# A change to a kernel

A Trainium2 kernel in Tile for eight cores. Each change is traced through the code before it is run; then its result is given, and at the end why.

## The inputs

From the reference program:

~~~python
D_MODEL = 1024
BATCH = 1
SEQ = 2048
DEPTH = 1
CTX_LEN = 256
GRID_W = 64
RET_HEADS = 4
RET_DK = 128
RET_DV = 128
RET_CHUNK = 128
RET_W = RET_HEADS * RET_DV
RET_SCALE = RET_DK ** -0.5
ATT_HEADS = 8
ATT_KV_HEADS = 2
ATT_GROUP = ATT_HEADS // ATT_KV_HEADS
ATT_HD = 64
ATT_W = ATT_HEADS * ATT_HD
ATT_SCALE = ATT_HD ** -0.5
Q_BLOCK = 128
MIX_W = RET_W + ATT_W
D_FF = 4 * D_MODEL
ROPE_BASE = 10000.0
EPS = 1e-6
RQ_OFF = 0
RK_OFF = RQ_OFF + RET_HEADS * RET_DK
RV_OFF = RK_OFF + RET_HEADS * RET_DK
RG_OFF = RV_OFF + RET_W
AQ_OFF = RG_OFF + RET_W
AK_OFF = AQ_OFF + ATT_W
AV_OFF = AK_OFF + ATT_KV_HEADS * ATT_HD
D_IN = AV_OFF + ATT_KV_HEADS * ATT_HD
SPLIT_IDX = [RK_OFF, RV_OFF, RG_OFF, AQ_OFF, AK_OFF, AV_OFF]
kernel_name = "hybrid_retention_gqa_dit_layer"
_drawn_inputs = setup_float32
def setup_float32(seed: int = 0) -> dict:
    key = jax.random.key(0)
    ks = jax.random.split(key, 17)
    f32 = jnp.float32
    nrm = lambda k, shape, s: jax.random.normal(k, shape, f32) * s
    base_rate = -(5.0 + jnp.arange(RET_HEADS, dtype=f32)) * np.float32(np.log(2.0))
    return {
        "x": nrm(ks[0], (BATCH, SEQ, D_MODEL), 1.0),
        "c": nrm(ks[1], (BATCH, D_MODEL), 1.0),
        "ctx": nrm(ks[2], (BATCH, CTX_LEN, D_MODEL), 1.0),
        "c_ctx": nrm(ks[3], (D_MODEL,), 1.0),
        "w_mod": nrm(ks[4], (DEPTH, D_MODEL, 6 * D_MODEL), 0.01),
        "b_mod": nrm(ks[5], (DEPTH, 6 * D_MODEL), 0.02),
        "norm1_g": 1.0 + nrm(ks[6], (DEPTH, D_MODEL), 0.02),
        "norm2_g": 1.0 + nrm(ks[7], (DEPTH, D_MODEL), 0.02),
        "w_in": nrm(ks[8], (DEPTH, D_MODEL, D_IN), D_MODEL ** -0.5),
        "w_out": nrm(ks[9], (DEPTH, MIX_W, D_MODEL), MIX_W ** -0.5),
        "ret_log_rate": base_rate[None, None, :] + nrm(ks[10], (DEPTH, 2, RET_HEADS), 0.05),
        "ret_gn_g": 1.0 + nrm(ks[11], (DEPTH, RET_W), 0.02),
        "q_norm_g": 1.0 + nrm(ks[12], (DEPTH, ATT_HD), 0.02),
        "k_norm_g": 1.0 + nrm(ks[13], (DEPTH, ATT_HD), 0.02),
        "w_ff1": nrm(ks[14], (DEPTH, D_MODEL, D_FF), D_MODEL ** -0.5),
        "w_ff2": nrm(ks[15], (DEPTH, D_FF, D_MODEL), D_FF ** -0.5),
        "final_norm_g": 1.0 + nrm(ks[16], (D_MODEL,), 0.02),
    }
def setup_float32(seed=0):
    import zlib
    import numpy as np
    out = dict(_drawn_inputs(seed))
    spreads = {}
    factors = {'ctx': 4.538,
     'c_ctx': 7.475,
     'norm1_g': 8.0,
     'norm2_g': 8.0,
     'ret_gn_g': 8.0,
     'q_norm_g': 8.0,
     'k_norm_g': 8.0,
     'final_norm_g': 2.86}
    for name, (base, spread) in spreads.items():
        noise = np.random.default_rng([zlib.crc32(name.encode()), seed]).standard_normal(out[name].shape)
        drawn = base * np.exp(spread * noise) if base else spread * noise
        out[name] = jnp.asarray(drawn.astype(out[name].dtype))
    for name, factor in factors.items():
        out[name] = (out[name] * factor).astype(out[name].dtype)
    return out
def setup_inputs():
    return {k: jnp.asarray(v).astype(jnp.bfloat16) for k, v in setup_float32(0).items()}
~~~

## The kernel

This version passes the check below. Parts that the changes do not touch are left out, as marked.

~~~python
import ml_dtypes
import numpy as np
import concourse.bass as bass
from concourse.libnrt import PhysicalAddress, get_dma_mask_from_physical, logical_to_physical_core_id
import concourse.tile as tile
from concourse import mybir
F = mybir.dt.float32
B = mybir.dt.bfloat16
AF = mybir.ActivationFunctionType
ALU = mybir.AluOpType
AX = mybir.AxisListType
GROUPS = [list(range(8))]
D = 1024
# ... lines 14 to 17 left out
def bc(ap, dim, n):
    shape = list(ap.shape)
    shape[dim] = n
    return ap.broadcast_to(shape)
# ... lines 22 to 29 left out
def _tables():
# ... lines 31 to 39 left out
    rope = np.concatenate(
# ... lines 41 to 44 left out
    ctxpos = np.stack([255 - pos, pos], -1).astype(f32)
# ... lines 46 to 54 left out
    reln = np.maximum(j + 128 - i, 0).astype(f32)
    const = np.concatenate([wpos.reshape(128, 4), qpos.reshape(128, 512), relp, reln], -1
    ).astype(ml_dtypes.bfloat16)
    return rope, ctxpos, const
def kernel(tc, ins, outs):
    nc = tc.nc
    rope_np, ctxpos_np, const_np = _tables()
# ... lines 62 to 68 stand in the diff
    class InOrder:
        def __init__(self, eng):
            self.eng, self.on, self.last = eng, False, None
        def put(self, m):
            if self.on and self.last is not None:
                tc.add_manual_dep(m.ins, self.last.ins.name, ORDER, reason="order")
            self.last = m
            return m
        def __getattr__(self, name):
            f = getattr(self.eng, name)
            if name not in ORDERED:
                return f
# ... lines 81 to 87 stand in the diff
    sb = es.enter_context(tc.tile_pool(name="sb", bufs=1))
    ph = es.enter_context(tc.tile_pool(name="ph", bufs=1))
    ps = es.enter_context(tc.tile_pool(name="ps", bufs=1, space=bass.MemoryType.PSUM))
    dr = es.enter_context(tc.tile_pool(name="dr", bufs=1, space=bass.MemoryType.DRAM))
    def T(shape, dt, name, tag=None, bufs=1):
        return sb.tile(shape, dt, name=name, tag=tag or name, bufs=bufs)
    class Region:
        def __init__(self, pool, base):
            self.pool, self.top, self.at, self.turn = pool, base, {}, {}
        def __call__(self, shape, dt, name, tag=None, bufs=1, size=None):
            tag = tag or name
            if tag not in self.at:
                n = size or int(np.prod(shape[1:])) * (4 if dt == F else 2)
                n = (n + 31) // 32 * 32
                self.at[tag] = [self.top + i * n for i in range(bufs)]
                self.top += n * bufs
                self.turn[tag] = 0
            o = self.at[tag][self.turn[tag] % len(self.at[tag])]
            self.turn[tag] += 1
            return self.pool.tile(list(shape), dt, name=f"{name}_{self.turn[tag]}", tag=f"{tag}_{name}_{self.turn[tag]}", bufs=1, offset=o)
    EARLY_BYTES = 43232
    TE = Region(ph, 0)
    TA = Region(ph, EARLY_BYTES)
    def PA(dt=F, shape=(128, 2, 512)):
        return ps.tile(list(shape), dt, name="pa", tag="pa", bufs=2)
    def PB(dt=F, shape=(128, 512)):
        return ps.tile(list(shape), dt, name="pb", tag="pb", bufs=2)
    turn = {"n": 0, "both": True}
    def PC(dt=F, shape=(128, 512)):
# ... lines 117 to 126 stand in the diff
    def soon(f):
        if stepping[0]:
            waiting.append(f)
        else:
            f()
    cc_in = TE([128, 2], B, "cc_in")
    sp.dma_start(out=cc_in[:, 0:1], in_=ins["c"][:, :].rearrange("o p -> p o"))
    sp.dma_start(out=cc_in[:, 1:2], in_=ins["c_ctx"][:].unsqueeze(1))
    wm = [TE([128, 2048], B, f"wm{i}", tag="wm", bufs=2) for i in range(3)]
    bulk(wm[0][:], ins["w_mod"][0, :, 0:2048])
    x = T([128, 2, D], B, "x")
    for t in range(2):
        bulk(x[:, t, :], ins["x"][0, t * 128:(t + 1) * 128, :])
    cx = TE([32, D], B, "cx", tag="rb", size=4096)
    act.dma_start(out=cx[:], in_=ins["ctx"][0])
    rows = TE([64, 128], B, "rows")
# ... lines 143 to 151 stand in the diff
    pool.dma_start(out=gk[:], in_=bc(ins["k_norm_g"][:, :], 0, 128))
    gq = TE([128, 64], B, "gq")
    pool.dma_start(out=gq[:], in_=bc(ins["q_norm_g"][:, :], 0, 128))
    rope = TE([128, 2, 256], F, "rope")
    ctxpos = TE([128, 2], F, "ctxpos")
    rate_o = TE([128, 1], B, "rate_o")
    const = TE([128, 1028], B, "const")
    wpos = const[:, 0:4].rearrange("p (t d) -> p t d", t=2)
    qpos = const[:, 4:516].rearrange("p (d i) -> p d i", d=2)
# ... lines 161 to 183 stand in the diff
        load_win(0, 512)
        load_win(1536, 2048)
    gn = TE([128, 512], B, "gn")
    fg = T([128, D], B, "fg")
    ident = T([128, 128], B, "ident")
    pool.memset(ident[:], 0.0)
    pool.affine_select(out=ident[:], in_=ident[:], compare_op=ALU.not_equal, fill=1.0, base=0, pattern=[[-1, 128]], channel_multiplier=1)
# ... lines 191 to 197 left out
    pool.tensor_scalar(ident_s[:], ident[:], RET_SCALE, None, op0=ALU.mult)
    one = T([128, 1], F, "one")
    vec.memset(one[:], 1.0)
    def rstd(dst, ss, scale):
        act.activation(dst, ss, AF.Ln, scale=scale, bias=eps[0:dst.shape[0], :])
        act.activation(dst, dst, AF.Exp, scale=-0.5)
    KA = [TA([128, 18, 128], B, f"ka{g}") for g in range(2)]
# ... lines 205 to 223 stand in the diff
    with tc.collective(replica_groups=GROUPS, shared_outs=[mod1g[:]], sems=1) as cc:
# ... lines 225 to 239 stand in the diff
    xn = TE([128, 2, D], B, "xn", tag="ra")
    cxn = TE([32, D], B, "cxn", tag="q2", size=4096)
    for t in range(2):
        vec.tensor_scalar(xn[:, t, :], x[:, t, :], rs1[:, t:t + 1], None, op0=ALU.mult)
    vec.tensor_scalar(cxn[:], cx[:], rs1[0:32, 2:3], None, op0=ALU.mult)
    bt_ps = PC()
# ... lines 246 to 275 stand in the diff
    def after_h(ins_, which):
        tc.add_manual_dep(ins_.ins, h_last[which].ins.name, ORDER, reason="later")
    rC, rS = rope[:, :, 0:128], rope[:, :, 128:256]
    aC, aS = arope[:, :, 0:64], arope[:, :, 64:128]
    gqs = TE([128, 64], F, "gqs")
    pool.tensor_scalar(gqs[:], gq[:], ATT_SCALE, None, op0=ALU.mult)
# ... lines 282 to 287 left out
    for (cd, sd, g) in ((kC, kS, gkf), (qC, qS, gqs)):
        pool.tensor_tensor(cd[:], aC, bc(g[:].unsqueeze(1), 1, 2), op=ALU.mult)
        for hf in range(2):
            pool.tensor_tensor(sd[:, :, hf * 32:hf * 32 + 32], aS[:, :, hf * 32:hf * 32 + 32],
                               bc(g[:, 32 - hf * 32:64 - hf * 32].unsqueeze(1), 1, 2), op=ALU.mult)
    def proj(c0, n, dst_view):
        for t in range(2):
            for k in range(8):
                pe.matmul(dst_view(t), hT[:, k, t * 128:(t + 1) * 128], w_in[:, k, c0:c0 + n], start=(k == 0), stop=(k == 7))
    def proj_ctx(c0, n, dst):
        for k in range(8):
            pe.matmul(dst, hT[:, k, 256:288], w_in[:, k, c0:c0 + n], start=(k == 0), stop=(k == 7))
    kvp = PA()
    proj(2560, 256, lambda t: kvp[:, t, 0:256])
    ckv = PB()
    proj_ctx(2560, 256, ckv[0:32, 0:256])
    snd = TA([128, 548], B, "snd")
# ... lines 305 to 307 left out
    sqk = TE([128, 3, 128], F, "sqk", tag="ra")
# ... lines 309 to 312 left out
    vec.tensor_reduce(ssk[:], sqk[:].rearrange("p t (h d) -> p (t h) d", h=2), axis=AX.X, op=ALU.add)
# ... lines 314 to 316 left out
    k1 = TE([128, 2, 2, 64], F, "k1", tag="rb")
    k2 = TE([128, 2, 2, 64], F, "k2", tag="q2")
    vec.tensor_tensor(k1[:], kview, bc(kC[:].unsqueeze(2), 2, 2), op=ALU.mult)
    for hf in range(2):
        vec.tensor_tensor(k2[:, :, :, hf * 32:hf * 32 + 32], kview[:, :, :, 32 - hf * 32:64 - hf * 32],
                          bc(kS[:, :, hf * 32:hf * 32 + 32].unsqueeze(2), 2, 2), op=ALU.mult)
    vec.tensor_tensor(k1[:], k1[:], k2[:], op=ALU.add)
    kr = TE([128, 2, 2, 64], B, "kr")
    vec.tensor_tensor(kr[:], k1[:], bc(rsk[:, 0:2, :].unsqueeze(3), 3, 64), op=ALU.mult)
    kc1 = TE([32, 2, 64], F, "kc1")
    vec.tensor_tensor(kc1[:], ckv[0:32, 0:128].rearrange("p (h d) -> p h d", h=2), bc(gkf[0:32, :].unsqueeze(1), 1, 2), op=ALU.mult)
    kcr = TE([32, 2, 64], B, "kcr")
    vec.tensor_tensor(kcr[:], kc1[:], bc(rsk[0:32, 2, :].unsqueeze(2), 2, 64), op=ALU.mult)
    for t in range(2):
        act.activation(snd[:, 256 + 130 * t:386 + 130 * t].rearrange("p (g c) -> p g c", g=2)[:, :, 0:64],
                       kvp[:, t, 128:256].rearrange("p (g c) -> p g c", g=2), AF.Copy)
    act.activation(vcs[:].rearrange("p (g c) -> p g c", g=2)[:, :, 0:64],
                   ckv[0:32, 128:256].rearrange("p (g c) -> p g c", g=2), AF.Copy)
    kt_ps = PC(B, (128, 288))
    for t in range(2):
        pe.transpose(kt_ps[:, t * 128:(t + 1) * 128], kr[:, t].rearrange("p h d -> p (h d)"), ident[:])
# ... lines 338 to 342 left out
    with tc.collective(replica_groups=GROUPS, shared_outs=[kvg[:], vcg[:]], sems=2) as cc:
        i1 = cc.remote_dma_broadcast_einops(kvg[:], snd[:], remote_sem=cc.sems[0], repeat="R p f -> S p R f")
        i2 = cc.remote_dma_broadcast_einops(vcg[:], vcs[:], remote_sem=cc.sems[1], repeat="R (j p) c -> S (R p) j c", sizes=dict(j=2))
        cc.wait_inc(cc.sems[0], i1, acquire=[kvg[:]])
        cc.wait_inc(cc.sems[1], i2, acquire=[vcg[:]])
# ... lines 348 to 386 left out
    def q_rope(t, eng):
# ... lines 388 to 391 left out
        if eng is pool:
            act.activation(f[:].rearrange("p h d -> p (h d)"), aqp[:, t], AF.Copy)
            src = f[:]
        else:
            src = aqp[:, t].rearrange("p (h d) -> p h d", h=8)
# ... lines 397 to 402 left out
    def q_pairs(t):
        tp = PC(B, (128, 4, 128))
# ... lines 405 to 416 left out
    def rope_ret(eng, src, e, b, dst):
        first = None
        for t in range(2):
            for hf in range(2):
                m = eng.tensor_tensor(b[:, t, :, hf * 64:hf * 64 + 64], src[:, t, :, 64 - hf * 64:128 - hf * 64],
                                  bc(rS[:, t, hf * 64:hf * 64 + 64].unsqueeze(1), 1, 4), op=ALU.mult)
                first = first or m
            eng.tensor_tensor(e[:, t], src[:, t], bc(rC[:, t].unsqueeze(1), 1, 4), op=ALU.mult)
            eng.tensor_tensor(dst[:, t], e[:, t], b[:, t], op=ALU.add)
        return first
    def tr_ret(src, dst, hp):
        tp = PC(B, (128, 2, 256))
        for hh in range(2):
            for t in range(2):
                pe.transpose(tp[:, hh, t * 128:(t + 1) * 128], src[:, t, hp * 2 + hh, :], ident[:])
        soon(lambda: act.activation(dst[:, hp * 2:hp * 2 + 2, :], tp[:], AF.Copy))
    rkp = PA()
    proj(512, 512, lambda t: rkp[:, t, :])
    rk = TA([128, 2, 4, 128], B, "rk")
    rks = TE([128, 2, 4, 128], F, "rks", tag="rb")
    rkb = TE([128, 2, 4, 128], F, "rkb", tag="q2")
    rope_ret(vec, rkp[:].rearrange("p t (h d) -> p t h d", h=4), rks, rkb, rk)
    crp = PB(F, (128, 2, 128))
    for v_ in range(2):
        for k in range(8):
            for h in range(4):
                c0 = 512 + 512 * v_ + 128 * h
                pe.matmul(crp[32 * h:32 * h + 32, v_, :], hT[:, k, 256:288], w_in[:, k, c0:c0 + 128],
                          start=(v_ == 0 and k == 0), stop=(k == 7), skip_group_check=True)
    crk = TE([128, 128], B, "crk")
    act.activation(crk[:], crp[:, 0, :], AF.Copy, scale=RET_SCALE)
# ... lines 448 to 450 left out
    rvp = PA()
    proj(1024, 512, lambda t: rvp[:, t, :])
    rv = TA([128, 2, 4, 128], B, "rv")
    act.activation(rv[:].rearrange("p t h d -> p t (h d)"), rvp[:], AF.Copy)
    m2s = T([128, 32], F, "m2s")
    A2 = T([128, 8], F, "A2")
    m2 = PC()
    for ch in range(32):
        pe.matmul(m2[:, ch:ch + 1], wm[1 + ch // 16][:, ch % 16 * 128:(ch % 16 + 1) * 128], cact[:, 0:1], start=True, stop=True)
# ... lines 460 to 462 left out
    with tc.collective(replica_groups=GROUPS, shared_outs=[mod2g[:]], sems=1) as cc:
        inc = cc.remote_dma_broadcast_einops(mod2g[:], mod2[:], remote_sem=cc.sems[0], repeat="R p f -> S p R f")
        cc.wait_inc(cc.sems[0], inc, acquire=[mod2g[:]])
    vec.tensor_reduce(m2s[:], mod2g[:].rearrange("p r f -> p f r"), axis=AX.X, op=ALU.add)
    vec.tensor_tensor(m2s[:], m2s[:], bT[:, 16:48], op=ALU.add)
    vec.tensor_scalar(A2[:], m2s[:, 16:24], 1.0, None, op0=ALU.add)
    vec.tensor_tensor(A2[:], A2[:], bT[:, 56:64], op=ALU.mult)
    g16 = T([128, 2, 8], B, "g16")
    for gi in range(2):
        vec.tensor_copy(g16[:, gi, :], m2s[:, 24 * gi:24 * gi + 8])
    rvw = T([128, 2, 4, 2, 128], B, "rvw", tag="x2")
    for d_ in range(2):
        pool.tensor_tensor(rvw[:, 1, :, d_, :], rv[:, 1], bc(wdecb[:, 1, d_, :].unsqueeze(2), 2, 128), op=ALU.mult)
    for h in range(4):
        for d_ in range(2):
            act.activation(rvw[:, 0, h, d_, :], rv[:, 0, h, :], AF.Copy, scale=wdecs[:, 0, d_, h:h + 1])
    q_rope(1, pool)
    w_out = T([128, 8, D], B, "w_out", tag="w_out")
    wo_src = ins["w_out"][0].rearrange("(k p) n -> p k n", p=128)
# ... lines 482 to 487 stand in the diff
        n0 = len(chain)
        for i in range(8):
            bulk(w1["a"][:, :, i * 256:(i + 1) * 256], w1_src[:, :, i * 256:(i + 1) * 256])
        tc.add_manual_dep(chain[n0].ins, scan_of["last"].ins.name, SYNC, reason="pace")
    def load_w1b():
        w1["b"] = ph.tile([128, 8, 2048], B, name="w1b", tag="w1b", bufs=1, offset=0)
        for i in range(8):
            bulk(w1["b"][:, :, i * 256:(i + 1) * 256], w1_src[:, :, 2048 + i * 256:2048 + (i + 1) * 256])
# ... lines 496 to 507 left out
    def scan_chunk(n_):
        u, c = n_ // 5, n_ % 5
        t, i = u // 4, u % 4
        if c == 0:
            mx_of[u] = TA([128, 2, 5], F, "mx", bufs=3)
        n = 512 if c < 4 else 256
        S = PA()
# ... lines 515 to 522 left out
    def scan_end(u):
# ... lines 524 to 526 left out
        tp = PB(B, (128, 2, 128))
        for g in range(2):
            pe.transpose(tp[0:65, g, :], qav[:, g], ident[:])
        act.activation(QA_of[u][0:65], tp[0:65], AF.Copy)
    def soft_bank(u, b):
        QA = QA_of[u]
        ST = PB(F, (128, 2, 2, 128))
# ... lines 534 to 536 left out
        P = TA([128, 2, 2, 128], B, "P", tag="P", bufs=4)
# ... lines 538 to 546 left out
    def soft_end(u):
        t, i = u // 4, u % 4
        O = O_of[0][:, u % 3]
        rl = TA([128, 2], F, "rl", tag="rl", bufs=2)
        vec.reciprocal(rl[:], O[:, :, 64:65].rearrange("p a b -> p (a b)"))
        vec.tensor_tensor(mix[t][:, 512:1024].rearrange("p (k i d) -> p i k d", k=2, i=4)[:, i], O[:, :, 0:64],
                          bc(rl[:].unsqueeze(2), 2, 64), op=ALU.mult)
    pend, O_of = [], []
    def flush():
        u, b = pend.pop(0)
        soft_pv(u, b)
        if b == 8:
            soft_end(u)
    ssend = T([128, 8, 2, 128], B, "ssend", tag="tmp")
    srecv = TA([128, 8, 2, 128], B, "srecv")
    def state_mm(h):
        sp_ps = PB(F, (128, 2, 2, 128))
        for t in range(2):
            pe.matmul(sp_ps[:, 0], rk[:, t, h, :], rvw[:, t, h], start=(t == 0), stop=(t == 1))
        pe.matmul(sp_ps[:, 1], crk[32 * h:32 * h + 32, :], crvw[32 * h:32 * h + 32], start=False, stop=True, skip_group_check=True)
        for d_ in range(2):
            scan_of["sent"] = act.activation(ssend[:, d_ * 4 + h], sp_ps[:, :, d_, :], AF.Copy)
    def state_send():
        with tc.collective(replica_groups=GROUPS, shared_outs=[srecv[:]], sems=1) as cc:
# ... lines 571 to 576 stand in the diff
    late_ps = {}
    def late_proj(what, t, k0, k1):
        c0 = 0 if what == "q" else 1536
        if k0 == 0:
            late_ps[what, t] = PC()
        rp = late_ps[what, t]
        for k in range(k0, k1):
            pe.matmul(rp[:], hT[:, k, t * 128:(t + 1) * 128], w_in[:, k, c0:c0 + 512], start=(k == 0), stop=(k == 7))
        if k1 == 8:
            if what == "q":
                act.activation(rqs[:, t].rearrange("p h d -> p (h d)"), rp[:], AF.Copy)
            else:
                vec.tensor_scalar(gate[t][:], rp[:], -80.0, None, op0=ALU.max)
# ... lines 590 to 596 stand in the diff
        else:
            sg = sg_of[t]
            act.activation(sg[:], sg[:], AF.Exp, scale=-1.0)
            pool.tensor_tensor(sg[:], sg[:], gate[t][:], op=ALU.mult)
            pool.tensor_tensor(gate[t][:], sg[:], gn[:], op=ALU.mult)
# ... lines 602 to 625 stand in the diff
    sT = TA([128, 4, 2, 256], B, "sT")
    def head_scores(h):
        sc = PC(F, (128, 2, 256))
        for jt in range(2):
            pe.matmul(sc[:, jt, :], rkT[:, h, jt * 128:(jt + 1) * 128], rqT[:, h, :], start=(jt == 0), stop=True, skip_group_check=True)
        vec.tensor_tensor(sT[:, h], sc[:], Dm[:, h, :].rearrange("p (j i) -> p j i", j=2), op=ALU.mult)
    qd_of = {}
    def q_decay(d_):
        if d_ == 0:
            qd_of[0] = TA([128, 2, 4, 256], B, "qd", tag="srecv")
        qd = qd_of[0]
        pool.tensor_tensor(qd[:, d_], rqT[:], dqs[d_][:], op=ALU.mult)
# ... lines 638 to 644 stand in the diff
            qd = qd_of[0]
            for h in range(4):
                for jt in range(2):
                    pe.matmul(ro[:, h, :], sT[:, h, jt, t * 128:(t + 1) * 128], rv[:, jt, h, :], start=(h == 0 and jt == 0), stop=False, skip_group_check=True)
                for d_ in range(2):
                    pe.matmul(ro[:, h, :], qd[:, d_, h, t * 128:(t + 1) * 128], frecv[:, d_ * 4 + h, :], start=False, stop=(d_ == 1), skip_group_check=True)
            for h in range(4):
                vec.bn_stats(st_[:, h, :], ro[:, h, :])
# ... lines 653 to 655 left out
        ro, mv = ro_of[t]
        if part == 1:
            rg_ = TA([128, 4], F, "rg_", tag="rg_", bufs=2)
            nb_ = TA([128, 4], F, "nb_", tag="nb_", bufs=2)
            ro_of[t, 1] = rg_, nb_
            act.activation(rg_[:], mv[:, :, 1:2].rearrange("p a b -> p (a b)"), AF.Ln, bias=eps[:])
            act.activation(rg_[:], rg_[:], AF.Exp, scale=-0.5)
# ... lines 663 to 665 left out
        if part == 2:
            ro_of[t, 2] = TA([128, 4, 128], B, "rn", tag="rq")
        rn = ro_of[t, 2]
        for h in (2 * part - 4, 2 * part - 3):
            act.activation(rn[:, h, :], ro[:, h, :], AF.Identity, scale=rg_[:, h:h + 1], bias=nb_[:, h:h + 1])
        if part == 3:
# ... lines 672 to 674 left out
    op_ = [None, None]
    h2T = [T([128, 8, 128], B, "h2T0"), None]
# ... lines 677 to 679 left out
    xn2 = x
    def out_a(t):
        mixT[t] = T([128, 8, 128], B, f"mixT{t}", tag="mixT" if t else "mixT0")
        mp = PC(B, (128, 8, 128))
        for k in range(8):
            pe.transpose(mp[:, k, :], mix[t][:, k * 128:(k + 1) * 128], ident[:])
        vec.tensor_copy(mixT[t][:], mp[:])
    def out_b(t, hf, bank, k0=0, k1=8):
        if k0 == 0:
            if hf == 0:
                x2[t] = T([128, D], F, f"x2_{t}", tag="x2" if t else "tmp")
            op_[t] = bank()
        op = op_[t]
        for k in range(k0, k1):
            pe.matmul(op[:], mixT[t][:, k, :], w_out[:, k, hf * 512:(hf + 1) * 512], start=(k == 0), stop=(k == 7))
        if k1 == 8:
            sl = slice(hf * 512, hf * 512 + 512)
            vec.tensor_tensor(x2[t][:, sl], op[:], gb[:, 0, sl], op=ALU.mult)
            vec.tensor_tensor(x2[t][:, sl], x2[t][:, sl], x[:, t, sl], op=ALU.add)
    def out_c(t, part):
        if part < 2:
            sl = slice(part * 512, part * 512 + 512)
            act.activation(junk[:, sl], x2[t][:, sl], AF.Square, accum_out=sh2[:, 2 * t + part:2 * t + part + 1])
            return
        if part == 2:
            vec.tensor_tensor(ss2[:, t:t + 1], sh2[:, 2 * t:2 * t + 1], sh2[:, 2 * t + 1:2 * t + 2], op=ALU.add)
            rstd(rs2[:, t:t + 1], ss2[:, t:t + 1], 1.0 / D)
            vec.tensor_scalar(xn2[:, t, :], x2[t][:], rs2[:, t:t + 1], None, op0=ALU.mult)
# ... lines 708 to 719 stand in the diff
    aT = [None, None]
    ff_ps = {}
    def ffn1(t, q4, bank, u0=0, u1=4):
        if q4 == 0 and u0 == 0:
            aT[t] = T([128, 32, 128], B, "aT1", tag="w_out") if t else ph.tile([128, 32, 128], B, name="aT0", tag="aT0", bufs=1, offset=32768)
        if u0 == 0:
            ff_ps[t] = bank(F, (128, 4, 128))
        fp = ff_ps[t]
        for u in range(u0, u1):
            f = q4 * 4 + u
            for k in range(8):
                pe.matmul(fp[:, u, :], w1["a" if f < 16 else "b"][:, k, f % 16 * 128:(f % 16 + 1) * 128], h2T[t][:, k, :],
                          start=(u == 0 and k == 0), stop=(k == 7), skip_group_check=True)
# ... lines 733 to 741 stand in the diff
        def spread():
            act.activation(grow[:], g_ps[0:16, 0:128], AF.Copy)
            sp.dma_start(out=gdr[:], in_=grow[:])
            sp.dma_start(out=gb[:].rearrange("p a d -> p (a d)"), in_=bc(gdr[:].rearrange("a d -> (a d)").unsqueeze(0), 0, 128))
            load_w1a()
        soon(spread)
# ... lines 748 to 754 stand in the diff
    late_proj("q", 0, 0, 4)
    scan_chunk(2)
    for h in range(4):
        state_mm(h)
    state_send()
    key_copy(0)
    late_proj("q", 0, 4, 8)
    scan_chunk(3)
    late_proj("q", 1, 0, 3)
    scan_chunk(4)
    key_copy(1)
    late_proj("q", 1, 3, 6)
# ... lines 767 to 813 stand in the diff
        soft_bank(u, b)
# ... lines 815 to 822 stand in the diff
        if b == 7 and u < 7:
            scan_end(u + 1)
        for f in fill.pop(st, []):
            f()
    stepping[0] = False
    while waiting:
# ... lines 829 to 851 stand in the diff
    for i in range(8):
        bulk(w2a[:, 2 * i:2 * i + 2, :], w2_src[:, 2 * i:2 * i + 2, :])
    turn["both"] = True
    for q4 in range(8):
        ffn1(1, q4, PB)
    for i in range(8):
        bulk(w2b[:, 2 * i:2 * i + 2, :], w2_src[:, 16 + 2 * i:18 + 2 * i, :])
# ... lines 859 to 862 left out
    def gather(n_, src):
        dst = yg[n_]
        with tc.collective(replica_groups=GROUPS, shared_outs=[dst[:]], sems=1, stream=f"rows{n_}") as cc:
            for arm in tc.SwitchCoreId([mybir.EngineType.Pool], n=128):
# ... lines 867 to 869 left out
                if r:
                    pa_ = PhysicalAddress.from_phys(to, node_id=arm.node_id_4)
                    cc.remote_dma(dst[:, r], src, remote_sem=cc.sems[0], pid=pa_.pnc, routing_id=pa_.rid,
                                  dma_engine_mask=get_dma_mask_from_physical(arm.pa.phys, to))
                else:
                    cc.wait_entry_barrier(synchronizes=[dst[:]])
                    n = sum(get_dma_mask_from_physical(logical_to_physical_core_id(chip + q, arm.node_id_4), to).bit_count() for q in range(1, 8))
                    cc.wait_inc(cc.sems[0], n, acquire=[dst[:]])
# ... lines 878 to 881 left out
    fo = PA()
# ... lines 883 to 888 left out
    for hf in range(2):
        sl = slice(hf * 512, hf * 512 + 512)
        vec.tensor_tensor(tmp[:, sl], fo[:, hf, :], gb[:, 1, sl], op=ALU.mult)
        vec.tensor_tensor(x2[0][:, sl], tmp[:, sl], x2[0][:, sl], op=ALU.add)
        act.activation(junk[:, sl], x2[0][:, sl], AF.Square, accum_out=sq[:, hf:hf + 1])
    vec.tensor_tensor(ss3[:], sq[:, 0:1], sq[:, 1:2], op=ALU.add)
    rstd(rs3[:], ss3[:], 1.0 / D)
    vec.scalar_tensor_tensor(y0[:], x2[0][:], rs3[:], fg[:], op0=ALU.mult, op1=ALU.mult)
    gather(0, y0[:])
    sp.dma_start(out=out_v[0, :, 0], in_=y0[:])
    act.dma_start(out=out_v[0, :, 1:4], in_=yg[0][:, 1:4])
    sp.dma_start(out=out_v[0, :, 4:8], in_=yg[0][:, 4:8])
    out_h = out[0].rearrange("(r t q p) (h c) -> t q h p r c", t=2, q=2, p=64, h=2)
    pairs = T([128, 128], F, "pairs")
    for hf in range(2):
        vec.tensor_tensor(pairs[:, hf * 64:hf * 64 + 64], ident[:, 0:64], ident[:, 64:128], op=ALU.add)
# ... lines 905 to 907 left out
    for hf in range(2):
# ... lines 909 to 911 left out
        pool.tensor_copy(rows2[pr, 1, :], fg[pr, cs])
        for q in range(2):
            sp.dma_start(out=x2p[pr, q, :], in_=x2[1][q * 64:q * 64 + 64, cs])
    fos = [PB() for _ in range(2)]
    def piece_mm(q, f0, f1):
        for f in range(f0, f1):
            for hf in range(2):
                m = pe.matmul(fos[q][hf * 64:hf * 64 + 64, :], aT[1][:, f, q * 64:q * 64 + 64],
                              (w2a if f < 16 else w2b)[:, f % 16, hf * 512:(hf + 1) * 512], start=(f == 0), stop=(f == 31), skip_group_check=True)
        return m
    def piece_out(q, after):
# ... lines 923 to 926 left out
        vec.tensor_tensor(x2p[:, q, :], tq[:], x2p[:, q, :], op=ALU.add)
        act.activation(junk[:, 0:512], x2p[:, q, :], AF.Square, accum_out=sq[:])
        sps = PC()
        m = pe.matmul(sps[:, 0:1], pairs[:], sq[:], start=True, stop=True)
        tc.add_manual_dep(m.ins, after.ins.name, ORDER, reason="order")
        rstd(rq_[:], sps[:, 0:1], 1.0 / D)
        vec.scalar_tensor_tensor(yp[:, q, :], x2p[:, q, :], rq_[:], rows2[:, 1, :], op0=ALU.mult, op1=ALU.mult)
        gather(1 + q, yp[:, q, :])
        for hf in range(2):
            pr = slice(hf * 64, hf * 64 + 64)
            e_ = sp if hf else act
# ... lines 938 to 946 stand in the diff
    es.close()
~~~

## The check

Each version is built for the chip and then run in the instruction-level simulator with its race detector on. The run must end, and the outputs must be finite and agree with the reference within bounds. A version can fail by a data race, a semaphore race, a deadlock, NaN or inf, wrong values, a read of memory that it has not written, or a refusal by the build. The simulator fills memory that was never written with NaN and refuses most reads of bytes that still belong to an earlier tile. Tile gives a tile its slot at its first write; tiles of one tag take their slots in the order in which the code first writes them, while other ready work may be reordered; a deadlock over slots is found when the kernel is built.

## Change 1, to the kernel above

~~~diff
--- before.py
+++ after.py
@@ -62,7 +62,7 @@
     rope_d = nc.inline_tensor(rope_np, name="rope_tab")
     ctxpos_d = nc.inline_tensor(ctxpos_np, name="ctxpos_tab")
     const_d = nc.inline_tensor(const_np, name="const_tab")
-    pool, sp = nc.gpsimd, nc.sync
+    sp = nc.sync
     out = outs[0]
     ORDER = mybir.DependencyInfo(mybir.DependencyClass.NoSync, mybir.DependencyReason.DATA)
     SYNC = mybir.DependencyInfo(mybir.DependencyClass.Sync, mybir.DependencyReason.DATA)
@@ -81,7 +81,7 @@
             return lambda *a, **k: self.put(f(*a, **k))
     ORDERED = {"matmul", "transpose", "activation", "tensor_tensor", "tensor_scalar", "tensor_reduce", "tensor_copy",
                "scalar_tensor_tensor", "reciprocal", "bn_stats", "bn_aggr"}
-    pe, act, vec = InOrder(nc.tensor), InOrder(nc.scalar), InOrder(nc.vector)
+    pe, act, vec, pool = InOrder(nc.tensor), InOrder(nc.scalar), InOrder(nc.vector), InOrder(nc.gpsimd)
     act.preload_act_table_set("natural_log_exp_and_others")
     from contextlib import ExitStack
     es = ExitStack()
@@ -117,10 +117,16 @@
         turn["n"] += 1
         tag = "po" if turn["both"] and turn["n"] % 2 else "pm"
         return ps.tile(list(shape), dt, name=tag, tag=tag, bufs=1)
+    halves = []
+    def PAh(dt=F, shape=(128, 512)):
+        if not halves:
+            two = PA(dt, (128, 2) + tuple(shape[1:]))
+            halves.extend([two[:, 0], two[:, 1]])
+        return halves.pop(0)
     chain = []
-    def bulk(dst, src):
+    def bulk(dst, src, pace=True):
         d = sp.dma_start(out=dst, in_=src)
-        if len(chain) >= 3:
+        if pace and len(chain) >= 3:
             tc.add_manual_dep(d.ins, chain[-3].ins.name, SYNC, reason="pace")
         chain.append(d)
     waiting, stepping = [], [False]
@@ -143,9 +149,6 @@
     act.dma_start(out=rows[0:48, :], in_=ins["b_mod"][0].rearrange("(c p) -> c p", p=128))
     act.dma_start(out=rows[48:56, :], in_=ins["norm1_g"][0].rearrange("(c p) -> c p", p=128))
     act.dma_start(out=rows[56:64, :], in_=ins["norm2_g"][0].rearrange("(c p) -> c p", p=128))
-    arope = TE([128, 2, 128], F, "arope")
-    apid = act.partition_id()
-    act.dma_start(out=arope[:], in_=rope_d[bass.ds(apid * 256, 256), 256:384].rearrange("(t p) f -> p t f", p=128))
     rate = T([128, 8], B, "rate")
     pool.dma_start(out=rate[:], in_=bc(ins["ret_log_rate"][:, :, :].rearrange("o d h -> o (d h)"), 0, 128))
     gk = TE([128, 64], B, "gk")
@@ -161,23 +164,30 @@
     relp, reln = const[:, 516:772], const[:, 772:1028]
     w_in = T([128, 8, 2816], B, "w_in", tag="w_in")
     win_src = ins["w_in"][0].rearrange("(k p) n -> p k n", p=128)
+    bulk(w_in[:, :, 2560:2816], win_src[:, :, 2560:2816], pace=False)
+    arope = TE([128, 2, 128], F, "arope")
+    apid = sp.partition_id()
+    sp.dma_start(out=arope[:], in_=rope_d[bass.ds(apid * 256, 256), 256:384].rearrange("(t p) f -> p t f", p=128))
+    bulk(w_in[:, :, 2048:2304], win_src[:, :, 2048:2304], pace=False)
     def load_win(a, b):
         m = (a + b) // 2
         bulk(w_in[:, :, a:m], win_src[:, :, a:m])
         bulk(w_in[:, :, m:b], win_src[:, :, m:b])
     def later_loads(after):
+        def small(eng_dma):
+            tc.add_manual_dep(eng_dma.ins, after.ins.name, SYNC, reason="pace")
         n0 = len(chain)
-        bulk(w_in[:, :, 2560:2816], win_src[:, :, 2560:2816])
-        tc.add_manual_dep(chain[n0].ins, after.ins.name, SYNC, reason="pace")
-        pid = sp.partition_id()
-        rl_dma = sp.dma_start(out=rope[:], in_=rope_d[bass.ds(pid * 256, 256), 0:256].rearrange("(t p) f -> p t f", p=128))
-        tc.add_manual_dep(rl_dma.ins, after.ins.name, SYNC, reason="pace")
-        load_win(2048, 2560)
+        bulk(w_in[:, :, 2304:2560], win_src[:, :, 2304:2560], pace=False)
+        small(chain[n0])
+        bulk(w_in[:, :, 512:768], win_src[:, :, 512:768], pace=False)
+        small(chain[n0 + 1])
+        pid = apid
         for g in range(4):
-            sp.dma_start(out=ctxpos[32 * g:32 * g + 32, :], in_=ctxpos_d[bass.ds(pid * 32, 32), :])
-        sp.dma_start(out=rate_o[:], in_=bc(ins["ret_log_rate"][:, :, :].rearrange("o d h -> (o d h)")[bass.ds(pid, 1)].unsqueeze(0), 0, 128))
-        sp.dma_start(out=const[:], in_=const_d[:])
-        load_win(512, 1024)
+            small(sp.dma_start(out=ctxpos[32 * g:32 * g + 32, :], in_=ctxpos_d[bass.ds(pid * 32, 32), :]))
+        small(sp.dma_start(out=rate_o[:], in_=bc(ins["ret_log_rate"][:, :, :].rearrange("o d h -> (o d h)")[bass.ds(pid, 1)].unsqueeze(0), 0, 128)))
+        small(sp.dma_start(out=const[:], in_=const_d[:]))
+        bulk(w_in[:, :, 768:1024], win_src[:, :, 768:1024])
+        small(sp.dma_start(out=rope[:], in_=rope_d[bass.ds(pid * 256, 256), 0:256].rearrange("(t p) f -> p t f", p=128)))
         load_win(1024, 1536)
         bulk(wm[1][:], ins["w_mod"][0, :, 2048:4096])
         bulk(wm[2][:], ins["w_mod"][0, :, 4096:6144])
@@ -205,19 +215,22 @@
     QAs = [TA([128, 2, 128], B, f"QA{i}") for i in range(3)]
     warm = TA([128, 512], B, "warm", tag="gate0")
     vec.memset(warm[:], 0.0)
-    wps = PB()
-    def keep_warm(n):
+    wps = PA()[:, 0]
+    def keep_warm(n, after=None):
         for i in range(n):
-            pe.matmul(wps[:, 0:256], warm[:, 0:128], warm[:, 0:256], start=True, stop=True)
+            m = pe.matmul(wps[:, 0:256], warm[:, 0:128], warm[:, 0:256], start=True, stop=True)
+            if after is not None:
+                tc.add_manual_dep(m.ins, after.ins.name, ORDER, reason="order")
     ce = TE([128, 2], F, "ce")
     act.activation(ce[:], cc_in[:], AF.Exp, scale=-1.0)
     vec.tensor_scalar(ce[:], ce[:], 1.0, 1e38, op0=ALU.add, op1=ALU.min)
     vec.reciprocal(ce[:], ce[:])
     cact = TE([128, 2], B, "cact")
-    vec.tensor_tensor(cact[:], ce[:], cc_in[:], op=ALU.mult)
+    c_end = vec.tensor_tensor(cact[:], ce[:], cc_in[:], op=ALU.mult)
+    keep_warm(20)
     m1 = PC()
     for ch in range(16):
-        pe.matmul(m1[:, 2 * ch:2 * ch + 2], wm[0][:, ch * 128:(ch + 1) * 128], cact[:], start=True, stop=True)
+        m1_end = pe.matmul(m1[:, 2 * ch:2 * ch + 2], wm[0][:, ch * 128:(ch + 1) * 128], cact[:], start=True, stop=True)
     mod1 = T([128, 32], F, "mod1")
     ev1 = vec.tensor_copy(mod1[:], m1[:, 0:32])
     mod1g = T([128, 8, 32], F, "mod1g")
@@ -225,15 +238,14 @@
         inc = cc.remote_dma_broadcast_einops(mod1g[:], mod1[:], remote_sem=cc.sems[0], repeat="R p f -> S p R f")
         cc.wait_inc(cc.sems[0], inc, acquire=[mod1g[:]])
     later_loads(ev1)
-    pool.dma_start(out=gn[:], in_=bc(ins["ret_gn_g"][:, :], 0, 128))
-    pool.dma_start(out=fg[:], in_=bc(ins["final_norm_g"][:].unsqueeze(0), 0, 128))
     junk = T([128, D], B, "junk")
     ssx = T([128, 3], F, "ssx")
     vec.memset(ssx[:], 1.0)
     for t in range(2):
         act.activation(junk[:], x[:, t, :], AF.Square, accum_out=ssx[:, t:t + 1])
     cx2 = TE([32, D], F, "cx2", tag="q2", size=4096)
-    vec.tensor_tensor(cx2[:], cx[:], cx[:], op=ALU.mult)
+    m = vec.tensor_tensor(cx2[:], cx[:], cx[:], op=ALU.mult)
+    tc.add_manual_dep(m.ins, c_end.ins.name, ORDER, reason="later")
     vec.tensor_reduce(ssx[0:32, 2:3], cx2[:], axis=AX.X, op=ALU.add)
     rs1 = T([128, 3], F, "rs1")
     rstd(rs1[:], ssx[:], 1.0 / D)
@@ -246,30 +258,30 @@
     pe.matmul(bt_ps[:, 0:64], rows[:], ident[0:64, 0:64], start=True, stop=True)
     bT = T([128, 64], F, "bT")
     vec.tensor_copy(bT[:], bt_ps[:, 0:64])
-    keep_warm(24)
-    xt_ps = PA(B, (128, 8, 256))
+    vec.tensor_scalar(bT[:, 8:16], bT[:, 8:16], 1.0, None, op0=ALU.add)
+    keep_warm(14, m1_end)
+    xt_ps = [PB(B, (128, 4, 256)) for _ in range(2)]
     for k in range(8):
         for t in range(2):
-            pe.transpose(xt_ps[:, k, t * 128:(t + 1) * 128], xn[:, t, k * 128:(k + 1) * 128], ident[:])
+            pe.transpose(xt_ps[k % 2][:, k // 2, t * 128:(t + 1) * 128], xn[:, t, k * 128:(k + 1) * 128], ident[:])
     cxt_ps = PC(B, (128, 8, 32))
     for k in range(8):
-        pe.transpose(cxt_ps[:, k, :], cxn[:, k * 128:(k + 1) * 128], ident[0:32, 0:32])
-    keep_warm(30)
+        m = pe.transpose(cxt_ps[:, k, :], cxn[:, k * 128:(k + 1) * 128], ident[0:32, 0:32])
+    keep_warm(12, m)
     m1s = T([128, 16, 2], F, "m1s")
     m1r = vec.tensor_reduce(m1s[:].rearrange("p a b -> p (a b)"), mod1g[:].rearrange("p r f -> p f r"), axis=AX.X, op=ALU.add)
     vec.tensor_tensor(m1s[:], m1s[:], bc(bT[:, 0:16].unsqueeze(2), 2, 2), op=ALU.add)
     for ms in ([pool.memset(KA[g][64:128, :, :], 1.0) for g in range(2)] + [pool.memset(QAs[i][64:128], 0.0) for i in range(3)]):
         tc.add_manual_dep(ms.ins, m1r.ins.name, SYNC, reason="later")
     A1 = T([128, 8, 2], F, "A1")
-    vec.tensor_scalar(A1[:], m1s[:, 8:16, :], 1.0, None, op0=ALU.add)
-    vec.tensor_tensor(A1[:], A1[:], bc(bT[:, 48:56].unsqueeze(2), 2, 2), op=ALU.mult)
+    vec.tensor_tensor(A1[:], m1s[:, 8:16, :], bc(bT[:, 48:56].unsqueeze(2), 2, 2), op=ALU.mult)
     hT = T([128, 8, 288], B, "hT", tag="hT")
     h_last = {}
     for k in range(8):
         if k % 2 == 0:
-            h_last["v"] = vec.tensor_scalar(hT[:, k, 0:256], xt_ps[:, k, :], A1[:, k, 0:1], m1s[:, k, 0:1], op0=ALU.mult, op1=ALU.add)
+            h_last["v"] = vec.tensor_scalar(hT[:, k, 0:256], xt_ps[k % 2][:, k // 2, :], A1[:, k, 0:1], m1s[:, k, 0:1], op0=ALU.mult, op1=ALU.add)
         else:
-            h_last["a"] = act.activation(hT[:, k, 0:256], xt_ps[:, k, :], AF.Identity, scale=A1[:, k, 0:1], bias=m1s[:, k, 0:1])
+            h_last["a"] = act.activation(hT[:, k, 0:256], xt_ps[k % 2][:, k // 2, :], AF.Identity, scale=A1[:, k, 0:1], bias=m1s[:, k, 0:1])
     cxh = TE([128, 8, 32], F, "cxh")
     vec.tensor_tensor(cxh[:], cxt_ps[:], bc(A1[:, :, 1:2], 2, 32), op=ALU.mult)
     h_last["v"] = vec.tensor_tensor(hT[:, :, 256:288], cxh[:], bc(m1s[:, 0:8, 1:2], 2, 32), op=ALU.add)
@@ -482,6 +494,9 @@
     w1_src = ins["w_ff1"][0].rearrange("(k p) n -> p k n", p=128)
     for i in range(4):
         bulk(w_out[:, 2 * i:2 * i + 2, :], wo_src[:, 2 * i:2 * i + 2, :])
+    for dst, src in ((gn, bc(ins["ret_gn_g"][:, :], 0, 128)), (fg, bc(ins["final_norm_g"][:].unsqueeze(0), 0, 128))):
+        d = sp.dma_start(out=dst[:], in_=src)
+        tc.add_manual_dep(d.ins, chain[-3].ins.name, SYNC, reason="pace")
     w1 = {}
     def load_w1a():
         w1["a"] = T([128, 8, 2048], B, "w1a", tag="w_in")
@@ -571,6 +586,7 @@
             inc = cc.remote_dma_broadcast_einops(srecv[:].rearrange("p r a f -> p r (a f)"), ssend[:].rearrange("p r a f -> p r (a f)"),
                                                  remote_sem=cc.sems[0], rearrange="R p S f -> S p R f")
             cc.wait_inc(cc.sems[0], inc, acquire=[srecv[:]])
+            pool.put(cc.last_trigger)
     rqs = TE([128, 2, 4, 128], F, "rqs", tag="ra")
     rq = TA([128, 2, 4, 128], B, "rq")
     gate = [TA([128, 512], B, f"gate{t}") for t in range(2)]
@@ -590,7 +606,7 @@
     sg_of = {}
     def gate_act(t, part):
         if part == 0:
-            sg_of[t] = TE([128, 512], F, "sg", tag="rb", size=4096)
+            sg_of[t] = TA([128, 512], F, "sg", tag="rkT") if t else TE([128, 512], F, "sg", tag="rb", size=4096)
             act.activation(sg_of[t][:], gate[t][:], AF.Exp, scale=-1.0)
         elif part == 1:
             act.activation(sg_of[t][:], sg_of[t][:], AF.Ln, bias=one[:])
@@ -602,24 +618,25 @@
     scan_of = {}
     def state_scan(part):
         if part == 0:
-            stt = TE([128, 8, 128], F, "stt", tag="ra")
+            stt = TE([128, 8, 128], F, "stt", tag="wm")
             scan_of["stt"] = stt
             scan_of["fsend"] = TA([128, 8, 128], B, "fsend", tag="rk")
-            for e in (vec, pool):
+            for e in (vec, act):
                 epid = e.partition_id()
                 scan_of[e] = e.snap(epid // 4, min_val=0, max_val=1)
             vec.tensor_reduce(stt[:, 0, :], srecv[:, :, 1, :].rearrange("p r f -> p f r"), axis=AX.X, op=ALU.add)
             return
         stt, fsend = scan_of["stt"], scan_of["fsend"]
         for i in (2 * part - 2, 2 * part - 1):
-            sl = {e: e.snap(scan_of[e] * (7 - 2 * i) + i, min_val=min(i, 7 - i), max_val=max(i, 7 - i)) for e in (vec, pool)}
-            scan_of["last"] = pool.tensor_copy(fsend[:, bass.ds(sl[pool], 1), :], stt[:, i:i + 1, :])
+            sl = {e: e.snap(scan_of[e] * (7 - 2 * i) + i, min_val=min(i, 7 - i), max_val=max(i, 7 - i)) for e in (vec, act)}
+            scan_of["last"] = act.activation(fsend[:, bass.ds(sl[act], 1), :], stt[:, i:i + 1, :], AF.Copy)
             if i < 7:
                 vec.scalar_tensor_tensor(stt[:, i + 1:i + 2, :], stt[:, i:i + 1, :], g256[:, 0:1], srecv[:, bass.ds(sl[vec], 1), 0, :], op0=ALU.mult, op1=ALU.add)
         if part == 4:
             with tc.collective(replica_groups=GROUPS, shared_outs=[frecv[:]], sems=1) as cc:
                 inc = cc.remote_dma_broadcast_einops(frecv[:], fsend[:], remote_sem=cc.sems[0], rearrange="R p S f -> S p R f")
                 cc.wait_inc(cc.sems[0], inc, acquire=[frecv[:]])
+                pool.put(cc.last_trigger)
     frecv = TA([128, 8, 128], B, "frecv")
     rqT = TA([128, 4, 256], B, "rqT")
     rkT = TA([128, 4, 256], B, "rkT")
@@ -638,7 +655,7 @@
     ro_of = {}
     def ret_out(t, part):
         if part == 0:
-            ro = PC(F, (128, 4, 128))
+            ro = PAh(F, (128, 4, 128)) if t else PC(F, (128, 4, 128))
             st_ = TA([128, 4, 6], F, "st_", tag="st_", bufs=2)
             mv = TA([128, 4, 2], F, "mv", tag="mv", bufs=2)
             ro_of[t] = ro, mv
@@ -708,12 +725,21 @@
             return
         if t:
             h2T[1] = T([128, 8, 128], B, "h2T1", tag="hT")
+        if t == 0:
+            if part == 3:
+                tp = PC(B, (128, 8, 128))
+                op_[0] = tp
+                for k in range(8):
+                    pe.transpose(tp[:, k, :], xn2[:, t, k * 128:(k + 1) * 128], ident[:])
+            for k in range(4 * part - 12, 4 * part - 8):
+                vec.tensor_scalar(h2T[t][:, k, :], op_[0][:, k, :], A2[:, k:k + 1], m2s[:, 8 + k:9 + k], op0=ALU.mult, op1=ALU.add)
+            return
         tps = [PC(B, (128, 4, 256)), PB(B, (128, 4, 256))]
         for k in range(8):
-            pe.transpose(tps[k // 4][:, k % 4, 0:128], xn2[:, t, k * 128:(k + 1) * 128], ident[:])
+            pe.transpose(tps[k % 2][:, k // 2, 0:128], xn2[:, t, k * 128:(k + 1) * 128], ident[:])
         for k in range(8):
-            src = tps[k // 4][:, k % 4, 0:128]
-            if k // 4 == 0:
+            src = tps[k % 2][:, k // 2, 0:128]
+            if k % 2 == 0:
                 vec.tensor_scalar(h2T[t][:, k, :], src, A2[:, k:k + 1], m2s[:, 8 + k:9 + k], op0=ALU.mult, op1=ALU.add)
             else:
                 act.activation(h2T[t][:, k, :], src, AF.Identity, scale=A2[:, k:k + 1], bias=m2s[:, 8 + k:9 + k])
@@ -733,9 +759,12 @@
         if u1 == 4:
             def square():
                 rl_ = T([128, 4, 128], B, "relu", tag="relu", bufs=2)
-                act.activation(rl_[:], fp[:], AF.Relu)
+                if t == 0:
+                    vec.tensor_scalar(rl_[:], fp[:], 0.0, None, op0=ALU.max)
+                else:
+                    act.activation(rl_[:], fp[:], AF.Relu)
                 (pool if t == 0 else vec).tensor_tensor(aT[t][:, q4 * 4:q4 * 4 + 4, :], rl_[:], rl_[:], op=ALU.mult)
-            soon(square)
+            square()
     def gate_rows():
         g_ps = PC(B, (128, 1024))
         pe.transpose(g_ps[0:16, 0:128], g16[:].rearrange("p a b -> p (a b)"), ident[:])
@@ -748,7 +777,7 @@
     grow = T([16, 128], B, "grow")
     gdr = dr.tile([16, 128], B, name="gdr")
     gb = T([128, 2, D], B, "gb")
-    pe.on = act.on = vec.on = True
+    pe.on = act.on = vec.on = pool.on = True
     LEAD = 9
     scan_chunk(0)
     scan_chunk(1)
@@ -767,47 +796,52 @@
     scan_chunk(5)
     late_proj("q", 1, 6, 8)
     rqb = TE([128, 2, 4, 128], F, "rqb", tag="q2")
-    tc.add_manual_dep(rope_ret(pool, rqs, rqs, rqb, rq).ins, scan_of["sent"].ins.name, SYNC, reason="send first")
+    rope_ret(pool, rqs, rqs, rqb, rq)
     scan_end(0)
     scan_chunk(6)
+    state_scan(0)
     turn["both"] = False
     late_proj("g", 0, 0, 4)
     scan_chunk(7)
+    state_scan(1)
+    state_scan(2)
     late_proj("g", 0, 4, 8)
     scan_chunk(8)
+    state_scan(3)
+    state_scan(4)
     O_of.append(ps.tile([128, 3, 2, 65], F, name="O_all", tag="po", bufs=1))
     fill = {}
     def at(step, f, *a):
         fill.setdefault(step, []).append(lambda: f(*a))
     for i_ in range(4):
-        at(i_, late_proj, "g", 1, 2 * i_, 2 * i_ + 2)
+        at(1 + i_, late_proj, "g", 1, 2 * i_, 2 * i_ + 2)
     for i_ in range(3):
-        at(1 + i_, gate_act, 0, i_)
-        at(10 + i_, gate_act, 1, i_)
-    for i_ in range(5):
-        at(2 + i_, state_scan, i_)
-    at(5, q_pairs, 1)
-    at(7, gate_rows)
+        at(2 + i_, gate_act, 0, i_)
+        at(59 + i_, gate_act, 1, i_)
+    at(6, q_pairs, 1)
+    at(8, gate_rows)
     for hp in range(2):
-        at(8 + 2 * hp, tr_ret, rk, rkT, hp)
-        at(13 + 2 * hp, tr_ret, rq, rqT, hp)
-        at(16 + hp, q_decay, hp)
+        at(10 + 3 * hp, tr_ret, rk, rkT, hp)
+        at(16 + 3 * hp, tr_ret, rq, rqT, hp)
+        at(20 + hp, q_decay, hp)
     for h in range(4):
-        at(17 + 2 * h, head_scores, h)
-    at(20, load_w1b)
-    for t in range(2):
-        at(27 + 6 * t, ret_out, t, 0)
-        for i_ in range(3):
-            at(30 + 6 * t + i_, ret_out, t, 1 + i_)
+        at(21 + 2 * h, head_scores, h)
+    at(22, load_w1b)
+    at(29, ret_out, 0, 0)
+    at(58, ret_out, 1, 0)
+    for i_ in range(3):
+        at(32 + i_, ret_out, 0, 1 + i_)
+        at(62 + i_, ret_out, 1, 1 + i_)
     at(39, out_a, 0)
     for hf in range(2):
         for i_ in range(2):
             at(41 + 3 * hf + i_, out_b, 0, hf, PC, 4 * i_, 4 * i_ + 4)
         at(44 + 3 * hf, out_c, 0, hf)
     at(48, out_c, 0, 2)
-    at(50, out_c, 0, 3)
+    at(51, out_c, 0, 3)
+    at(52, out_c, 0, 4)
     for q in range(16):
-        at(53 + q + q // 4, ffn1, 0, q // 4, PC, q % 4, q % 4 + 1)
+        at(54 + q + q // 8, ffn1, 0, q // 4, PAh if q >= 4 else PC, q % 4, q % 4 + 1)
     stepping[0] = True
     for st in range(72):
         u, b = st // 9, st % 9
@@ -815,8 +849,10 @@
         while waiting:
             waiting.pop(0)()
         pend.append((u, b))
-        if len(pend) > 2:
-            flush()
+        if b != 2:
+            for _ in range(2 if b == 3 else 1):
+                if len(pend) > 2:
+                    flush()
         n0, n1 = LEAD + st * 5 // 9, LEAD + (st + 1) * 5 // 9
         for n_ in range(n0, min(n1, 40)):
             scan_chunk(n_)
@@ -829,23 +865,23 @@
         waiting.pop(0)()
     assert not fill
     flush()
-    ffn1(0, 4, PC, 0, 2)
+    ffn1(0, 4, PAh, 0, 2)
     flush()
-    ffn1(0, 4, PC, 2, 4)
+    ffn1(0, 4, PAh, 2, 4)
     turn["both"] = True
-    ffn1(0, 5, PC, 0, 2)
+    ffn1(0, 5, PAh, 0, 2)
     out_a(1)
-    ffn1(0, 5, PC, 2, 4)
+    ffn1(0, 5, PAh, 2, 4)
     out_b(1, 0, PB)
     out_c(1, 0)
     out_b(1, 1, PB)
-    ffn1(0, 6, PC)
+    ffn1(0, 6, PAh)
     out_c(1, 1)
     out_c(1, 2)
-    ffn1(0, 7, PC, 0, 2)
+    ffn1(0, 7, PAh, 0, 2)
     out_c(1, 3)
-    ffn1(0, 7, PC, 2, 4)
-    act.on = vec.on = False
+    ffn1(0, 7, PAh, 2, 4)
+    act.on = vec.on = pool.on = False
     w2_src = ins["w_ff2"][0].rearrange("(k p) n -> p k n", p=128)
     w2a = ph.tile([128, 16, D], B, name="w2a", tag="w2a", bufs=1, offset=EARLY_BYTES)
     w2b = T([128, 16, D], B, "w2b", tag="w_in")
@@ -938,9 +974,9 @@
             e_.dma_start(out=out_h[1, q, hf, :, 0], in_=yp[pr, q, :])
             e_.dma_start(out=out_h[1, q, hf, :, 1:8], in_=yg[1 + q][pr, 1:8])
     piece_mm(0, 0, 32)
-    mid = piece_mm(1, 0, 16)
+    mid = piece_mm(1, 0, 24)
     piece_out(0, mid)
-    end = piece_mm(1, 16, 32)
+    end = piece_mm(1, 24, 32)
     piece_out(1, end)
     print("regions", TE.top, TA.top)
     assert TE.top <= EARLY_BYTES
~~~

### Trace

1. Hunks in diff order.
- `pool` becomes an `InOrder` wrapper like `pe`, `act` and `vec`.
- `PAh` hands out the two banks of one `pa` tile. `bulk` gains `pace`.
- `arope` and the first `w_in` columns (2560:2816, 2048:2304) load early on `sp`; `later_loads` is reordered.
- `wps` moves from `pb` to `pa`; `xt_ps` becomes two `pb` tiles. The +1 of A1 is folded into `bT[:, 8:16]`.
- `gn` and `fg` load later, on `sp`.
- `pool.put(cc.last_trigger)` is added after two collectives.
- `sg` for t=1 goes to TA tag `rkT`; `stt` goes to TE tag `wm`. The `fsend` copies move from `pool` to `act`.
- `ret_out(1)` uses `PAh`. `out_c(0)` splits into parts 3 and 4 on `vec`. `square` is no longer deferred.
- `state_scan(0..4)` moves ahead of the step loop; the fill steps are renumbered; flushing around b=2 and b=3 changes; the tail uses `PAh` and 24/8 pieces.

2. Early loads: are all `w_in` columns still covered before use? 2560:2816, 2048:2304, 2304:2560, 512:768, 768:1024, 1024:1536, and `load_win(0, 512)`, `load_win(1536, 2048)` cover 0:2816 with no hole. `apid` comes from `sp.partition_id()` and is used only by `sp` DMAs. `arope` is written before `aC, aS` are read.

3. PSUM of the prologue. `xt_ps` tiles are 4*256*2 = 2048 bytes, one bank each, selected by `k % 2`, column block `k // 2` from 0 to 3. Even k is read by `vec` and odd k by `act`, so each bank has one reader, after the transposes. `ckv = PB()` is third on `pb` and waits for a bank of the two `xt_ps` tiles, whose reads come earlier in the code. `wps` holds one `pa` slot until the last `keep_warm(12, m)`; `kvp` takes the other.

4. The folded one: `bT[:, 8:16]` gets +1.0, then `m1s` adds `bT[:, 0:16]`, so `m1s[:, 8:16]` already holds 1+scale and A1 is its product with `bT[:, 48:56]`. `m2s` uses `bT[:, 16:48]` and A2 uses 56:64, both untouched. The values agree.

5. `PAh` accounting. Pops: `ret_out(1,0)` at step 58, ffn1 q4=1 at 58, q4=2 at 63, q4=3 at 67, then q4=4..7 in the tail: eight pops, four `pa` tiles, list empty at the end. Do scan chunks compete? `LEAD + (st+1)*5//9` reaches 40 at st=55 (9+280//9=40), so no `PA` of a scan chunk is left at 58. The third tile needs the first one, whose last reads are `ret_out(1,3)` at 64 and the q4=1 square at 61. That order runs forward.

6. `pm` with `both` False: `late_proj("g",1)` holds it over steps 1 to 4, `q_pairs` 6, `gate_rows` 8, `tr_ret` 10, 13, 16, 19, `head_scores` 21 to 27, `ro` 29 to 34, `out_a` 39, `out_b` 41/42 and 44/45, `out_c` 51/52, ffn1 54 to 57. No two overlap in code order. `out_c` part 3 covers k 0..3 and part 4 covers k 4..7.

7. `stt` in `wm`: the fourth use of a two-slot tag lands in slot 1, the bytes of `wm[1]`, 4096 bytes against 8*128*4 = 4096. The readers of `wm[1]` are the `m2` matmuls, earlier in the code. `sg` for t=1 in `rkT`: 2048 bytes each; `rkT` is last read by `head_scores(3)` at step 27, `sg` is written at 59.

8. `fsend`: `scan_of["fsend"] = TA([128, 8, 128], B, "fsend", tag="rk")`. Tag `rk` was made by `rk = TA([128, 2, 4, 128], B, "rk")` with one slot of 2048 bytes, so `fsend` occupies exactly the bytes of `rk`. Who still reads `rk`? `state_mm` reads it before, but so does `at(10 + 3 * hp, tr_ret, rk, rkT, hp)`: PE transposes at steps 10 and 13. `fsend` is first written in `state_scan(1)`, now called right after `scan_chunk(7)`, before step 0.

9. Does this already hold in the version before? There `state_scan(1)` ran at step 3 and `tr_ret(rk)` at 8 and 10, so the write also preceded the reads in the code. But the writer was `pool.tensor_copy`, and `pool` was the bare `nc.gpsimd`, with no order edges. A tile gets its bytes only after the earlier tile is released by all its accessors, so the Pool copies could be held until the transposes of step 10 were done, while the other engines went on. Only `frecv` and `load_w1a` waited on them, and both have later consumers.

10. The writer now is `scan_of["last"] = act.activation(fsend[...], ...)`, with `act.on` True. Each following ACT activation gets a manual dependency on the previous one through `put`. Can ACT proceed past the first `fsend` copy? That copy waits for `rk` to be released, hence for the PE transposes of `tr_ret(rk, rkT, 1)` at step 13.

11. Do those transposes need ACT work placed after the copy? `tr_ret(rk, rkT, 0)` at step 10 takes `PC`, always `pm` by then, and its tile is emptied by `soon(lambda: act.activation(dst[...], tp[:], AF.Copy))`, on ACT behind the `fsend` copy. `tr_ret(rk, rkT, 1)` at step 13 also takes `pm`, a single slot, so its first transpose needs that ACT copy. Earlier still, `gate_rows` at step 8 holds `pm` until `act.activation(grow[:], g_ps[0:16, 0:128], AF.Copy)`, again on ACT behind the copy.

12. The cycle: ACT `fsend` copy → release of `rk` → PE transposes of step 13 → slot `pm` → ACT copy of step 10's `tp` → ACT order → the `fsend` copy. Could the scheduler reorder to break it? The ACT order edges are manual dependencies, and tiles of one tag are first written in code order, so `pm` cannot go to the second transpose first. A second path closes too: PE is in order, and `scan_end(1)` at step 7 has `act.activation(QA_of[u][0:65], tp[0:65], AF.Copy)`, also stuck behind the copy. The Trainium skill adds nothing that helps: it calls the ScalarE queue strict FIFO, and here ACT work cannot overtake a blocked copy because of the manual order edges.

13. Remaining places. `pool.put(cc.last_trigger)` needs an `.ins` on the trigger; its definition is not printed. The trigger for `frecv` would also hold Pool behind `fsend`, which only adds to the same stall. The `load_w1a` wait on `scan_of["last"]` is downstream. `piece_mm(1, 0, 24)` and `(1, 24, 32)` still cover f 0..31. The `activation` write to a register-held slot of `fsend` is in SBUF with bf16 output, and its slot index is snapped on ACT itself.

14. Weighing. No race or wrong value appears on the printed lines. The `fsend`/`rk` alias, harmless while an unordered Pool did the copies, becomes a cycle once an ordered ACT does them ahead of the reads of `rk`. It holds on every schedule and is met when the build allocates slots. The forecast is a deadlock.

Verdict before the run: it deadlocks (chance of passing: 4 in 100).

### Result

The version deadlocked.

~~~text
concourse.bass_interp.DeadlockException: Deadlock detected!
Tile w1a_1023 (needed by I-1025, InstDMACopy from kernel.py::128) is waiting for a slot of tag 'w_in' of pool 'sb' (bufs=1); all of that tag's slots are held by w_in_132.
Tile fsend_2_826 (needed by I-841, InstActivation from kernel.py::81) is waiting for a slot of tag 'rk_fsend_2' of pool 'ph' (bufs=1); live tiles on the bytes of that tag's free slots: rk_1_533.
Tile pb_892 (needed by I-893, InstMatmult from kernel.py::81) is waiting for a slot of tag 'pb' (without tag= or offset=, a tile's tag is its name) of pool 'ps' (bufs=2); all of that tag's slots are held by pb_870, pb_877.
If the tiles on a line above must be live at the same time, raise bufs= for their tag or give some of them another tag.
If tiles on the same bytes must be live at the same time, give one of them other bytes, for example with offset= or a larger ring window.
Core 0, ins I-843, InstActivation from kernel.py::81 deadlocked waiting for instruction I-841, InstActivation from kernel.py::81 to complete in instruction I-843
Core 0, ins I-845, InstActivation from kernel.py::81 deadlocked waiting for instruction I-841, InstActivation from kernel.py::81 to complete in instruction I-845
Core 0, ins I-862, InstActivation from kernel.py::81 deadlocked waiting for instruction I-86
~~~

## Trying a fix

Step 12 found this fault: I-841 is its ACT copy, `fsend_2_826` its tile, and `rk_1_533` the live tile on those bytes; the `w_in` and `pb` lines are likely downstream, and the message is cut. A repair needs other bytes for `fsend`; the second `wm` slot adds none.

~~~diff
--- before.py
+++ after.py
@@ -621,5 +621,5 @@
             stt = TE([128, 8, 128], F, "stt", tag="wm")
             scan_of["stt"] = stt
-            scan_of["fsend"] = TA([128, 8, 128], B, "fsend", tag="rk")
+            scan_of["fsend"] = TE([128, 8, 128], B, "fsend", tag="wm")
             for e in (vec, act):
                 epid = e.partition_id()
~~~

`stt` and `fsend` are consecutive uses of the two-slot tag `wm`, so they get different slots of 4096 bytes, and `fsend` needs 2048. Both slots' weights are last read by the `m2` matmuls, before the scan. `load_w1b` then waits for the send, which needs nothing from it. `rk` stays live for its transposes. Space does not grow. The remaining risk is a second fault hidden by the deadlock in the renumbered steps or the `PAh` halves. Chance of passing: 84 in 100.

The patched version passed the check.

The pass confirms that giving `fsend` other bytes ends the deadlock, with the ACT copies and their order kept, though the patched version was not run on a chip. The patch cures the fault for the check, adds no forced order and gives up no part of the change. Other bytes are not the only repair, as the try has it: making both `tr_ret` calls on `rk` before `state_scan(1)` would also break this cycle. `load_w1b` now also waits until `fsend` is sent. That the `w_in` and `pb` lines are downstream rested partly on left-out lines. No printed line calls for another mend.

## Why change 1 failed

The rule comes from the check's description and the result's message: a tile takes its slot at its first write, and that write waits while an earlier tile on the same bytes is live. Before the change these copies ran on bare `nc.gpsimd`, with no order edges, so a copy waiting for `rk` put no forced order on the ACT work that the transposes of `rk` needed.

On a chip. The build stops while the instructions are being ordered, so no program exists and nothing reaches a chip.

The trace in hindsight. The forecast was right. Steps 8 and 10 to 12 decided it, and they hold. In step 9 the word "Only" is too narrow: the Pool copies read `stt`, so `load_w1b`, which writes over the early region from offset 0, waited for them too. Its data also has only later consumers, so the forecast is unchanged. The trace closed the loop through `pm` (`gate_rows` and the `tr_ret` tiles) and through `scan_end(1)` at step 7; the reported stall comes earlier, on `pb`, likely at the third `soft_bank`, which the trace did not name. The pass of the patched version, which keeps `pool.put(cc.last_trigger)`, `PAh`, the new fill steps and `stt` in `wm`, settles for the check step 13's doubt about the trigger and the `PAh` and `pm` orders of steps 5 and 6.

To carry over. When a write into a buffer that shares bytes with an older tile runs on an engine with forced order, list every later reader of the older tile and check that none needs work queued behind that write.
